# A change to a kernel

A Trainium2 kernel in raw Bass. Each change is traced through the code before it is run; then its result is given, and at the end why.

## The inputs

From the reference program:

~~~python
D_MODEL = 1024
BATCH = 1
SEQ = 512
DEPTH = 2
GRID_W = 64
Q_BLOCK = 128
ROPE_THETA = 10000.0
EPS = 1e-6
GQA_HEADS = 8
GQA_KV_HEADS = 2
GQA_GROUP = GQA_HEADS // GQA_KV_HEADS
GQA_HEAD_DIM = 64
GQA_WIDTH = GQA_HEADS * GQA_HEAD_DIM
GQA_KV_WIDTH = GQA_KV_HEADS * GQA_HEAD_DIM
MLA_HEADS = 8
MLA_Q_RANK = 256
MLA_KV_RANK = 128
MLA_NOPE_DIM = 64
MLA_ROPE_DIM = 32
MLA_V_DIM = 64
MLA_QK_DIM = MLA_NOPE_DIM + MLA_ROPE_DIM
MLA_WIDTH = MLA_HEADS * MLA_V_DIM
MIX_WIDTH = GQA_WIDTH + MLA_WIDTH
IN_SIZES = (GQA_WIDTH, GQA_KV_WIDTH, GQA_KV_WIDTH, MLA_Q_RANK, MLA_KV_RANK + MLA_ROPE_DIM)
IN_WIDTH = sum(IN_SIZES)
IN_OFFSETS = tuple(int(v) for v in np.cumsum(IN_SIZES)[:-1])
MEM_TOKENS = 256
MEM_HEADS = 4
MEM_HEAD_DIM = 128
MEM_WIDTH = MEM_HEADS * MEM_HEAD_DIM
N_EXPERTS = 16
EXPERT_FF = 512
EC_CAPACITY_FACTOR = 2
CHUNK = 64
D_MIX = D_MODEL
A_WIDTH = D_MIX // 4
A_HEADS = 4
A_HEAD_DIM = A_WIDTH // A_HEADS
A_BLOCK = 128
POOL_WINDOWS = (2, 4, 8, 16)
def setup_inputs(seed=0):
    out = dict(first_inputs(seed))
    for name, value in second_inputs(seed + 1).items():
        if name != "x":
            out[name + "_2"] = value
    return out
def setup_inputs(seed=0):
    import zlib
    import numpy as np
    out = dict(_drawn_inputs(seed))
    spreads = {}
    factors = {'ln_mem': 7.04, 'ln_mem_kv': 4.555, 'a_vnorm_g_2': 4.468, 'conv_b_2': 2.714}
    for name, (base, spread) in spreads.items():
        noise = np.random.default_rng([zlib.crc32(name.encode()), seed]).standard_normal(out[name].shape)
        drawn = base * np.exp(spread * noise) if base else spread * noise
        out[name] = __import__('jax').numpy.asarray(drawn.astype(out[name].dtype))
    for name, factor in factors.items():
        out[name] = (out[name] * factor).astype(out[name].dtype)
    return out
~~~

## The kernel

This version passes the check below. Parts that the changes do not touch are left out, as marked.

~~~python
from contextlib import ExitStack
import concourse.bass as bass
from concourse import mybir
F32 = mybir.dt.float32
F32R = mybir.dt.float32r
ALU = mybir.AluOpType
ACT = mybir.ActivationFunctionType
AX = mybir.AxisListType
EPS = 1e-6
KB = 1024
NT = 4
D = 1024
# ... lines 13 to 34 left out
    def __init__(self, sem, step=1):
        self.sem, self.step, self.n, self.val, self.strict = sem, step, 0, {}, False
    def mark(self, *keys):
        self.n += self.step
        for k in keys:
            self.val[k] = self.n
        return self.sem, self.step
    def point(self, *key):
        self.val[key] = self.n
    def at(self, *key):
        assert not self.strict or key in self.val, key
        return self.sem, self.val.get(key, 0)
    def free(self, b, n):
        return self.sem, self.val.get(("free", b, n), 0)
class Queue:
    def __init__(self, eng):
        self.eng, self.seen = eng, {}
    def wait_ge(self, sem, value):
        if self.seen.get(id(sem), 0) < value:
            self.eng.wait_ge(sem, value)
            self.seen[id(sem)] = value
class Dry:
    def same(self, *a, **k):
        return self
    matmul = transpose = activation = tensor_tensor = tensor_scalar = scalar_tensor_tensor = same
    tensor_copy = tensor_reduce = reciprocal = max = match_replace = tensor_tensor_scan = same
    memset = dma_start = indirect_dma_start = wait_ge = then_inc = same
SEQ = dict(mix=(4, 0, 1, 2, 3, 5, 6, 7), mem=(0, 1, 2, 3))
POS = {kind: {p: i for i, p in enumerate(seq)} for kind, seq in SEQ.items()}
ROUTE = (37, FIRST2 - 1)
# ... lines 65 to 71 stand in the diff
OSQ_SUM = {3: (0, 3), 6: (4, 6), 7: (7, None)}
def place(i):
    if N1 <= i < N1 + 3:
        return NS + i - N1
    return i if i < N1 else (i - 3) % NS
class Order:
    def __init__(self):
        self.steps, self.later, self.last = [], [], []
        self.banks = [dict(i=i, held=False, since=0, n=0) for i in range(8)]
        self.turn = 0
        self.cur = self.loaded = self.split = 0
        self.limit = NCH
        self.rel = set()
        self.held = None
        self.sbank = {}
        self.rb = []
    def do(self, *step):
        self.steps.append(step)
    def take(self):
        b = min((b for b in self.banks if not b["held"]), key=lambda b: b["since"])
        b["held"] = True
        b["n"] += 1
        return b["i"], b["n"] - 1
    def drop(self, u):
        b = self.banks[u[0]]
        assert b["held"] and b["n"] - 1 == u[1]
        self.turn += 1
        b["held"], b["since"] = False, self.turn
    def tick(self):
        now, self.later = self.later, []
# ... lines 102 to 109 left out
    def load(self, after=None):
# ... lines 111 to 169 left out
    def tm(self, src, K, ntile, out, before={}):
# ... lines 171 to 188 left out
    def om(self, src, K, h, out, before={}):
# ... lines 190 to 216 left out
    def scale(self, ns, between=lambda: None):
# ... lines 218 to 229 left out
    def head(self, ns, s, scaled=True):
        two = [(self.chunk(), self.take()) for _ in range(2)]
# ... lines 232 to 243 left out
        self.scale(ns, third)
# ... lines 245 to 248 left out
    def spread(self, l, tile, then):
# ... lines 250 to 256 left out
        def rows():
            rb, past = self.rb.pop(0)
            self.do("rows", l, tile, rb, past)
# ... lines 260 to 265 left out
        self.later.append(rows)
# ... lines 267 to 342 left out
    def mixer(self, l):
# ... lines 344 to 355 left out
        def lat(name, tiles):
            def st1():
                u = self.take()
                self.do("stat", l, name, u)
                self.drop(u)
                def fin(b2):
                    self.do("lat", l, name, b2)
                    self.drop(b2)
                self.spread(l, name, fin)
            self.later.append(st1)
        proj("c0")
        proj("c1")
        i, u = self.chunk(), self.take()
        self.do("kraw", l, i, u)
        self.rel.add(i)
        lat("cq", ("c0", "c1"))
        proj("ckv")
        self.do("kscale", l, u)
        self.drop(u)
        self.later.append(lambda: lat("ck", ("ckv",)))
        def head_tile(tile):
            proj(tile)
            self.tick()
            def st1():
                u = self.take()
                self.do("stat", l, tile, u)
                self.drop(u)
                def st2(b2):
                    self.do("head_norm", l, tile, b2)
                    self.drop(b2)
# ... lines 386 to 391 stand in the diff
                    else:
                        self.later.append(st3)
                self.spread(l, tile, st2)
            self.later.append(st1)
        head_tile("k")
        u = self.take()
        self.do("ksum", l, u)
        self.do("krope", l, u)
        self.drop(u)
        for t in ("q0", "q1", "q2", "q3"):
            head_tile(t)
        i, u = self.fm(s, ns)
        self.do("vT", l, u, i)
        self.drop(u)
        self.do("point", "hdone", l)
        self.do("mk_rope", l, 0)
        self.tick()
        def turn_v():
            u = self.take()
            self.do("turn_v", l, u)
            self.drop(u)
        self.later.append(turn_v)
        i0, i1 = self.chunk(1), self.chunk(1)
        for t in range(6):
            u = self.take()
            self.do("mq" if t > 1 else "mqr", l, t - 2 if t > 1 else t, u, i0, i1)
            self.drop(u)
            if t in (1, 3, 5):
                self.tick()
            if t == 1:
                self.do("mqr_out", l, 0)
        self.rel |= {i0, i1}
        i = self.chunk(0)
        for p in range(4):
            u = self.take()
            self.do("mk", l, p, u, i)
            self.drop(u)
        self.tick()
        for p in range(1, 4):
            self.do("mk_rope", l, p)
        for m in range(NT):
            u = self.take()
            self.do("vm", l, m, u, i)
            self.drop(u)
        self.rel.add(i)
        self.do("point", "latent", l)
        def between(n):
            j, r = divmod(n - 1, 8)
# ... lines 440 to 450 stand in the diff
                self.do("mqr_out", l, 1)
            if n in halves:
                self.do("whi_half", l, self.split, halves[n])
            if n - 1 in halves:
                self.half_split(l, halves[n - 1])
        halves = {42: 0, 46: 1, 50: 0, 54: 1}
        self.attention("mix", l, 8, 2, 512, between)
        self.do("point", "attended", l)
        self.do("mem_load", l)
        def rows():
            self.tick()
            self.do("mem_rows", l)
        self.om(("y", l), 8, 0, self.residual(3 * l + 1), {(0, 1): self.tick, 1: self.tick, (1, 2): rows, 3: self.flush})
        self.om(("y", l), 8, 1, self.residual(3 * l + 1),
                {c: lambda c=c: self.feat(("memkv", l), 2, 4 * c - 4) for c in (1, 2)})
    def memory(self, l):
        self.do("point", "memory", l)
        self.do("early", l)
        self.limit = self.cur + (17 - NK1 if l else 17)
        ns = 3 * l + 1
        def key(j):
            i, u = self.fm(("memkv", l), None, 256)
            self.do("mem_k", l, j, u, i)
            self.drop(u)
        def nstat():
            u = self.take()
            self.do("nstat", ns, u)
            self.drop(u)
        def nturn():
            u = self.take()
# ... lines 481 to 487 left out
        else:
            key(0)
            key(1)
            self.scale(ns, keys)
# ... lines 492 to 951 left out
def f(ap):
    return ap.bitcast(F32)
class Layout:
    def __init__(self, nc, ps, dram):
        self.ps, self.dram = ps, dram
        n = [0]
        def at(name, off, shape, dt=F32):
            n[0] += 1
            return nc.alloc_sbuf_tensor_at(f"{name}_{n[0]}", shape, dt, offset=B0 + off)
# ... lines 961 to 979 left out
        self.st = at("st", oc, [128, 256])
# ... lines 981 to 1005 left out
        self.one = c0[:, C_ONE:C_ONE + 1]
# ... lines 1007 to 1012 left out
        self.qs = [A(f"qs{i}", (16 + 2 * i if i < 4 else 2 * i) * KB, [128, 512], F32R) for i in range(8)]
        self.kh = [A(f"kh{i}", (4, 24)[i] * KB, [128, 512], F32R) for i in range(2)]
        self.kl = [A(f"kl{i}", (6, 26)[i] * KB, [128, 512], F32R) for i in range(2)]
# ... lines 1016 to 1023 left out
        self.raw = [at(f"raw{i}", o, [128, 512]) for i, o in enumerate(slot[:3] + [OA, OA + 2 * KB])]
        self.sq = [at(f"sq{i}", o + 2 * KB, [128, 512]) for i, o in enumerate(slot)]
        self.osq = [self.raw[0], self.sq[0], self.raw[1], self.sq[1]]
# ... lines 1027 to 1118 left out
            self.acts["inner", l] = acts_of(self.inh, self.inl, 22)
    def pair(self, kind, l, p, h):
        if kind == "mem":
            return [(self.qT[:, p, :], self.kT[:, p, :])], lambda kt: self.mV[:, kt, 128 * p:128 * p + 128]
        if p < 4:
            q, j = self.qs[2 * p + h], p // 2
            return [(q, self.kh[j][:, :]), (q, self.kl[j][:, :])], lambda kt: self.vg[:, kt, 64 * j:64 * j + 64]
        j = 2 * (p - 4) + h
        return [(self.mq[:, j, :], self.mk[:, j, :])], lambda kt: self.vm[:, kt, 64 * j:64 * j + 64]
    def latq(self, t):
        return (t[:, 0:512].rearrange("p (h c) -> p h c", h=8), t[:, 512:768].rearrange("p (h c) -> p h c", h=8))
    def latq_in(self, t):
        x = t[:, :].rearrange("p (h c) -> p h c", h=8)
        return x[:, :, 0:64], x[:, :, 64:96]
    def expert(self, l, i):
        wg, wu, wd = self.dram["wg"], self.dram["wu"], self.dram["wd"]
        if i < 16:
            j, r = 0, i
        elif i < 184:
            j, r = divmod(i - 16, 24)
            j += r < 16
        if i >= 160:
            j, r = (6, i - 144) if i < 168 else (7, i - 168)
        if r < 16:
            kc, s, e = r // 4, r // 2 % 2, r % 2
            return (wg, wu)[s][l, 2 * j + e, kc * 256:(kc + 1) * 256, :].rearrange("(p k) n -> p (k n)", p=128)
        k, e = divmod(r - 16, 2)
        return wd[l, 2 * j + e, k * 128:(k + 1) * 128, :]
SLOT = dict(c0=0, c1=1, ckv=2, k=3, q0=4, q1=0, q2=1, q3=2)
STAT = dict(cq=(("c0", "c1"), 16, 1, 1.0 / 256), ck=(("ckv",), 20, 1, 1.0 / 128), k=(("k",), 24, 2, 1.0 / 64))
# ... lines 1149 to 1155 stand in the diff
VEC0 = {"mix": "ln_mix", "memkv": "ln_mem_kv", "mem": "ln_mem", "moe": "ln_ffn"}
SRC = {0: ("mix", 0), 1: ("mem", 0), 2: ("moe", 0), 3: ("mix", 1), 4: ("mem", 1), 5: ("moe", 1), 6: ("mix2", 0),
       7: ("ffn", 0), 8: ("mix2", 1), 9: ("ffn", 1)}
ROWS = {ns: 8 if ns == 6 else 0 for ns in range(10)}
def gain(M, s, l, k):
    if (s, l) == ("mix2", 0):
        return M.lng1[:, k:k + 1]
    if s in VEC0:
        c = l * NV1 + V1[VEC0[s]][0] + k
    else:
        c = 2 * NV1 + l * NV2 + V2[{"mix2": "norm1", "ffn": "norm2"}[s]][0] + k
    return M.vecs[:, c:c + 1]
def vec1(M, l, n, k=0):
    c = l * NV1 + V1[n][0] + k
    return M.vecs[:, c:c + 1]
def vec2(M, l, n, k=0):
    c = 2 * NV1 + l * NV2 + V2[n][0] + k
    return M.vecs[:, c:c + 1]
def all_before(q, S, *point):
    q.wait_ge(*S.pe.at("point", *point))
    q.wait_ge(*S.act.at("point", *point))
    q.wait_ge(*S.dve.at("point", *point))
    q.wait_ge(*S.pool.at("point", *point))
def pe_program(eng, S, M, steps):
    q, pe = Queue(eng), eng
    def claim(u):
        b, n = u
        if n:
            q.wait_ge(*S.act.free(b, n - 1))
            q.wait_ge(*S.dve.free(b, n - 1))
# ... lines 1186 to 1198 left out
    for name, *a in steps:
# ... lines 1200 to 1258 left out
        elif name == "nturn":
# ... lines 1260 to 1267 left out
            for m in range(NT):
                t = pe.transpose(o[:, m * 128:(m + 1) * 128], M.st[:, c + m:c + m + 1].to_broadcast([128, 128]), M.ident)
# ... lines 1270 to 1347 left out
        elif name == "stat":
            l, tile, u = a
            tiles, col, n, mul = STAT[tile]
            o = claim(u)
            for m in range(NT):
                for i, x in enumerate(tiles):
                    q.wait_ge(*S.act.at("proj", l, x))
                    t = pe.matmul(o[:, m * n:(m + 1) * n], M.sq[SLOT[x]][:, m * 128:(m + 1) * 128],
                                  M.one if n == 1 else M.b64, start=i == 0, stop=i == len(tiles) - 1)
            t.then_inc(*S.pe.mark(("stat", l, tile)))
        elif name == "turned":
# ... lines 1359 to 1362 left out
            else:
                q.wait_ge(*(S.act if tile in HEADS else S.dve).at("rows", l, tile))
                r = M.tmp[4 + rb] if rb < 2 else M.t2[2]
            for m in range(NT):
                c = COL[tile][0] + m
                x = M.st[:, c:c + 1].to_broadcast([128, 128]) if rb is None else r[:, m * 128:(m + 1) * 128]
# ... lines 1369 to 1413 left out
        elif name == "scores":
# ... lines 1415 to 1420 left out
            if p < 4:
                q.wait_ge(*S.dup[p // 2].at("dup", l))
                q.wait_ge(*S.pool.at("heads", l, f"q{p}", h))
# ... lines 1424 to 1706 left out
def act_program(eng, S, M, steps):
# ... lines 1708 to 1710 left out
    for name, *a in steps:
# ... lines 1712 to 1718 left out
        elif name == "x_sq":
            m, = a
            q.wait_ge(*S.x_in[m].at("x_in"))
            ac.activation(M.xsq[:, m, :], M.xn[:, m, :], ACT.Square, scale=1.0 / 32.0,
# ... lines 1723 to 1728 left out
        elif name == "prep":
# ... lines 1730 to 1732 left out
            if src[0] != "moe":
                q.wait_ge(*S.vec.at("vec"))
                copy(M.acts[src][k][0], M.x[:, k, :], ("hi", src, k), scale=gain(M, *src, k))
# ... lines 1736 to 1765 left out
        elif name == "feat":
# ... lines 1767 to 1771 left out
            for k, u in enumerate(us, k0):
                q.wait_ge(*S.pe.at("feat", s, l, k))
                copy(M.acts[s, l][k][0][:, 0:N], M.ps[u[0]][:, 0:N], ("hi", (s, l), k), scale=gain(M, s, l, k))
                if l == 0:
                    q.wait_ge(*S.pe.at("osum", l, 7))
                    q.wait_ge(*S.dve.at("y", l, 0, 3))
                    copy(M.mT1[:, k, :], M.ps[u[0]][:, 0:N], ("feat_ahead", k), scale=gain(M, s, 1, k))
        elif name == "close":
# ... lines 1780 to 1782 left out
            ac.activation(b[:, :], M.xt[:, m, h * 512:(h + 1) * 512], ACT.Square, scale=1.0 / 32.0,
                          accum_out=M.st[:, 4 * h + m:4 * h + m + 1]).then_inc(
                *S.act.mark(("ss", 10, m, h), ("free",) + u))
        elif name == "final":
            m, = a
            q.wait_ge(*S.pool.at("scale", 10, m))
            q.wait_ge(*S.dve.at("closed", m))
            q.wait_ge(*S.pe.at("point", "closing", m))
            copy(M.xn[:, m, 0:512], M.xt[:, m, 0:512], ("final", m), scale=M.st[:, 8 + m:9 + m])
        elif name == "xt":
            m, half, u = a
            q.wait_ge(*S.pe.at("xt", m, half))
            copy(M.xt[:, m, half * 512:half * 512 + 512], M.ps[u[0]][:, :], ("xt", m, half), ("free",) + u)
        elif name == "proj":
            l, tile, u, i = a
            s = SLOT[tile]
            q.wait_ge(*S.dve.at("rs", i))
            past = {"q1": "cq", "q2": "cq", "q3": "ck"}.get(tile)
            if past:
                q.wait_ge(*S.dve.at("lat", l, past))
                q.wait_ge(*S.pe.at("stat", l, past))
            copy(M.raw[s][:, :], M.ps[u[0]][:, :], ("raw", l, tile))
            copy(M.sq[s][:, :], M.ps[u[0]][:, :], ("proj", l, tile), ("free",) + u, f=ACT.Square)
        elif name == "lat":
            l, t, u = a
            for i, tile in enumerate(STAT[t][0]):
                q.wait_ge(*S.dve.at("lat", l, t, i))
                hi = (M.cqh if t == "cq" else M.ckh)[:, i, :]
                copy(hi, M.tmp[i][:, :], ("hi", (t, l), i))
        elif name == "rows":
            l, tile, rb, past = a
            if tile not in HEADS:
                continue
            col, n = COL[tile]
            q.wait_ge(*S.pool.at("pow", l, tile))
# ... lines 1818 to 1824 stand in the diff
                continue
            q.wait_ge(*S.dve.at("head_rot", l, tile))
            r = slice(64 * g, 64 * g + 64)
            if tile == "k":
                copy(M.kh[g][r, :], M.raw[SLOT[tile]][r, :], ("kh", l, g), scale=64 ** -0.5)
            else:
                copy(M.qs[2 * int(tile[1]) + g][r, :], M.raw[SLOT[tile]][r, :], ("qh", l, tile, g), ("heads", l, tile, g))
        elif name == "vT":
            l, u, i = a
            q.wait_ge(*S.dve.at("rs", i))
            copy(M.PT["mix"][0][:, 0, :], M.ps[u[0]][:, :], ("vT", l), ("free",) + u)
        elif name == "turn_v":
            l, u = a
            q.wait_ge(*S.pe.at("turn_v", l))
            copy(M.vg[:, :, :], M.ps[u[0]][:, :].rearrange("p (m v) -> p m v", m=4), ("vg", l), ("free",) + u)
        elif name == "mq":
            l, p, u, i0, i1 = a
            q.wait_ge(*S.pe.at("mq", l, p))
            copy(M.mq[0:64, 2 * p, :], M.ps[u[0]][0:64, :], ("mq", l, p), ("free",) + u, scale=96 ** -0.5)
        elif name == "mk":
            l, p, u, i = a
            q.wait_ge(*S.pe.at("mk", l, p))
            copy(M.mk[0:64, 2 * p, :], M.ps[u[0]][0:64, :], ("mk", l, p), ("free",) + u)
        elif name == "vm":
            l, m, u, i = a
            q.wait_ge(*S.pe.at("vm", l, m))
            for t in ("k", "q0"):
                q.wait_ge(*S.dve.at("head_rot", l, t))
            copy(M.vm[:, m, :], M.ps[u[0]][:, :], ("vm", l, m), ("free",) + u)
        elif name == "scores":
# ... lines 1855 to 1874 left out
            if g >= len(PT):
                q.wait_ge(*S.pe.at("values", kind, l, SEQ[kind][(g - len(PT)) // NHEAD[kind]]))
            elif kind == "mix" and g == 2:
                q.wait_ge(*S.pe.at("point", "latent", l))
                q.wait_ge(*S.pool.at("point", "latent", l))
                for m in range(4):
                    q.wait_ge(*S.mk[m].at("mk", l))
            elif kind == "mix" and g in (1, 3):
                q.wait_ge(*S.mqr[g // 2].at("mqr", l))
            copy(PT[g % len(PT)][:, :, qt * 128:(qt + 1) * 128],
                 M.ps[u[0]][:, 0:NKEY[kind]].rearrange("p (k q) -> p k q", k=KT), ("PT", kind, l, n), ("free",) + u)
        elif name == "mscores":
            l, d, u = a
            c = 64 + 8 * (d % 4)
            q.wait_ge(*S.dve.at("mng", l, d))
            if d > 1:
                q.wait_ge(*S.pe.at("mturn", l, d - 2))
            for i in range(2):
                copy(M.Pr["mem"][d % 2][:, i, :], M.ps[u[0]][:, i * 256:(i + 1) * 256], ("mexp", l, d), ("free",) + u,
                     f=ACT.Exp, bias=M.st[:, c + i:c + 1 + i],
                     accum_out=M.st[:, c + 4 + i:c + 5 + i])
        elif name == "mturn":
            l, d, u = a
            p, qd = divmod(d, 2)
            q.wait_ge(*S.pe.at("mturn", l, d))
            if p > 2:
                q.wait_ge(*S.pe.at("values", "mem", l, p - 3))
            copy(M.PT["mem"][p % 3][:, :, qd * 256:(qd + 1) * 256], M.ps[u[0]][:, :].rearrange("p (k q) -> p k q", k=2),
                 ("PT", "mem", l, d), ("free",) + u)
        elif name == "att_copy":
# ... lines 1905 to 1911 stand in the diff
            kind, l, p, u = a
            if kind == "mem":
                q.wait_ge(*S.pe.at("values", kind, l, p))
                q.wait_ge(*S.pe.at("point", "memory", l))
                copy(M.moh[:, p, :], M.ps[u[0]][:, :], ("hi", ("mo", l), p))
                continue
            if p == 7:
                q.wait_ge(*S.dve.at("oT", l, p))
                q.wait_ge(*S.pool.at("osq_add", l, OSQ_PAST[p]))
                copy(M.osq[OSQ[p]][:, :], M.oT[:, POS["mix"][p], :], ("osq", l, p), f=ACT.Square)
        elif name == "orow":
            l, g, u = a
            if g == 0:
                q.wait_ge(*S.pe.at("turned", l, "o0"))
                q.wait_ge(*S.pool.at("heads", l, "q3"))
                copy(M.raw[2][:, :], M.ps[u[0]][:, :], ("orow", l), ("free",) + u)
        elif name == "y":
            l, g, j, u = a
            q.wait_ge(*S.dve.at("y", l, g, j))
            q.wait_ge(*S.pe.at("point", "latent", l))
            q.wait_ge(*S.pe.at("values", "mix", l, 4 * g + 3))
            copy((M.y1h if g else M.ygh)[:, j, :], M.tmp[j % 2][:, :], ("hi", ("y", l), 4 * g + j))
        elif name == "mem_rows":
            l, = a
            for m in range(2):
                q.wait_ge(*S.mem_in[m].at("mem", l))
                ac.activation(M.mj[:, m, :], M.mx[:, m, :], ACT.Square, scale=1.0 / 32.0,
                              accum_out=M.st[:, 12 + m:13 + m]).then_inc(*S.act.mark(("mj", l, m)))
        elif name == "mem_k":
            l, j, u, i = a
# ... lines 1942 to 1948 left out
        elif name == "mem_q":
            l, j, u, i = a
            q.wait_ge(*S.dve.at("rs", i))
            copy(M.qT[:, j, :], M.ps[u[0]][:, :], ("mem_q", l, j), ("free",) + u, scale=128 ** -0.5)
# ... lines 1953 to 1983 left out
        elif name == "gx":
# ... lines 1985 to 1987 left out
            for k, u in enumerate(us):
                q.wait_ge(*S.pe.at("gx", l, k))
                copy(M.xin[:, k, :], M.ps[u[0]][:, 0:128], ("gx", l, k), ("free",) + u,
                     scale=M.gperm[:, 8 * l + k:8 * l + k + 1])
        elif name == "xT":
# ... lines 1993 to 1997 left out
            for i in range(2 if j == 0 and h == 0 else 0, 4):
                k = 4 * h + i
                copy(M.xin[:, k, :], M.ps[u[0]][:, i * 128:(i + 1) * 128],
                     *((("xin", l, j, h), ("free",) + u) if i == 3 else ()), scale=M.gperm[:, 8 * l + k:8 * l + k + 1])
        elif name == "act":
# ... lines 2003 to 2007 left out
            copy(M.th[:, :], M.ps[G[0]][:, :], ("th", l, j), f=ACT.Tanh, scale=M.st[:, 168 + j:169 + j])
# ... lines 2009 to 2016 left out
        elif name == "yout":
# ... lines 2018 to 2022 left out
            copy(M.Yh[:, h * 512:(h + 1) * 512], M.ps[u[0]][:, :], ("Yh", l, j, h),
                 scale=M.st[:, 160 + j:161 + j])
# ... lines 2025 to 2038 left out
        elif name == "blend":
            l, j, u = a
            q.wait_ge(*S.pe.at("blend", l, j))
            copy(M.xb[j][:, 16:528], M.ps[u[0]][:, :], ("blend", l, j), ("free",) + u, scale=vec2(M, l, "b_scale", j))
        elif name == "V2":
# ... lines 2044 to 2046 left out
            copy(M.V[:, m, :], M.ps[u[0]][:, :], ("V2", l, m), ("free",) + u, scale=M.st[:, c:c + 1])
# ... lines 2048 to 2079 left out
        elif name == "silu_g":
            l, j, u, i = a
            q.wait_ge(*S.dve.at("rs", i))
            copy(M.g[:, j, :], M.ps[u[0]][:, :], ("tanh_g", l, j), f=ACT.Tanh, scale=0.5)
# ... lines 2084 to 2089 left out
        elif name == "conv":
# ... lines 2091 to 2098 left out
            copy(M.t3[s + c][:, :], M.ps[u[0]][:, :], ("conv", l, j, c), f=ACT.Identity, bias=vec2(M, l, "conv_b", t),
                 scale=vec2(M, l, "conv_w", 88 + t))
        elif name == "taps":
            l, j, c, u = a
            if c == 0:
                s = 3 * (j % 2)
                q.wait_ge(*S.dve.at("conv", l, j, 0))
                copy(M.t3[s + 2][:, :], M.t3[s][:, :], ("tanh_f", l, j), f=ACT.Tanh, scale=0.5)
# ... lines 2107 to 2110 left out
def pool_program(eng, S, M, steps):
    q, gp = Queue(eng), eng
    def after_own():
        if S.pool.n:
            q.wait_ge(S.pool.sem, S.pool.n)
    def power(o, n, *keys):
        after_own()
        gp.tensor_tensor(o, o, M.mhalf[:, 0:n], ALU.pow).then_inc(*S.pool.mark(*keys))
    q.wait_ge(*S.c0.at("c0"))
    q.wait_ge(*S.vec.at("vec"))
    for name, *a in steps:
        if name == "point":
            S.pool.point("point", *a)
        elif name == "closed":
# ... lines 2125 to 2128 left out
            gp.tensor_scalar(o, o, EPS, None, ALU.add).then_inc(*S.pool.mark(("closed", m)))
        elif name == "final":
            m, = a
            q.wait_ge(*S.dve.at("ss", 10, m))
            power(M.st[:, 8 + m:9 + m], 1, ("scale", 10, m))
        elif name == "prep":
# ... lines 2135 to 2137 left out
            q.wait_ge(*S.act.at("nsq", ns, k))
            if k == 1:
                q.wait_ge(*S.act.at("nsq", ns, 0))
            after_own()
            gp.tensor_tensor(M.nacc[:, :], (M.nsq[0] if k == 1 else M.nacc)[:, :], M.nsq[k % 2][:, :], ALU.add).then_inc(
                *S.pool.mark(("nacc", ns, k)))
        elif name == "nstat0":
            q.wait_ge(*S.dve.at("nstat", 0))
            power(M.st[:, 0:4], 4, ("npow", 0))
        elif name == "nstat":
            ns, u = a
            q.wait_ge(*S.dve.at("nstat", ns))
            power(M.st[:, 0:4], 4, ("npow", ns))
        elif name == "nstat6":
            for part, c in ((0, 0), (1, 4)):
                q.wait_ge(*S.dve.at("nstat6", part))
                power(M.st[:, c:c + 4], 4, ("npow6", part))
        elif name == "stat":
            l, tile, u = a
            q.wait_ge(*S.dve.at("stat", l, tile))
            col, n = COL[tile]
            power(M.st[:, col:col + NT * n], NT * n, ("pow", l, tile))
        elif name == "att_out":
            kind, l, p, u = a
            if kind == "mem" or p == 7:
                continue
            q.wait_ge(*S.dve.at("oT", l, p))
            after_own()
            o = M.oT[:, POS["mix"][p], :]
            gp.tensor_tensor(M.osq[OSQ[p]][:, :], o, o, ALU.mult).then_inc(*S.pool.mark(("osq", l, p)))
# ... lines 2168 to 2178 stand in the diff
            after_own()
            x = M.osq[OSQ[OSQ_ADD[p]]][:, :]
            gp.tensor_tensor(x, x, M.osq[OSQ[p]][:, :], ALU.add).then_inc(*S.pool.mark(("osq_add", l, p)))
        elif name == "oscale":
            l, g, u = a
            q.wait_ge(*S.dve.at("oscale", l, g))
            power(M.st[:, 16 + 4 * g:20 + 4 * g], 4, ("pow", l, "o%d" % g))
        elif name == "head_rot":
            l, tile = a
            q.wait_ge(*S.dve.at("head_norm", l, tile))
            q.wait_ge(*S.rope.at("rope", l))
# ... lines 2190 to 2195 stand in the diff
            l, g, j, u = a
            if g == 0:
                q.wait_ge(*S.act.at("hi", ("y", l), j))
                after_own()
                gp.tensor_tensor(M.ygl[:, j, :], M.tmp[j % 2][:, :], f(M.ygh[:, j, :]), ALU.subtract).then_inc(
                    *S.pool.mark(("lo", ("y", l), j)))
        elif name == "mem_rows":
            l, = a
            for m in range(2):
                c = M.st[:, 12 + m:13 + m]
                q.wait_ge(*S.act.at("mj", l, m))
                after_own()
                gp.tensor_scalar(c, c, EPS, None, ALU.add).then_inc(*S.pool.mark())
                power(c, 1, ("mem_scale", l, m))
        elif name == "softmax0":
            l, u = a
            all_before(q, S, "moe", l)
            after_own()
            gp.memset(M.ones[:, :], 1.0).then_inc(*S.pool.mark(("ones", l)))
        elif name == "fetch":
            l, j = a
            q.wait_ge(*S.dve.at("idx", l, j))
            for m in range(NT):
                q.wait_ge(*S.xrow[m].at("xrow", l))
            if j:
                q.wait_ge(*S.pe.at("xT", l, j - 1, 1))
            q.wait_ge(*S.act.at("xg", l, NT - 1))
            gp.indirect_dma_start(M.xr[:, :], None, M.dram["xrow"][l][:, :],
                                  bass.IndirectOffsetOnAxis(M.idx[:, j:j + 1], 0)).then_inc(
                *S.xr.mark(("xr", l, j)))
        elif name == "m2_zero":
            l, = a
            q.wait_ge(*S.pe.at("nturn", 6 + 2 * l, int(l == 0)))
            for t in M.xb + M.ps2:
                after_own()
                gp.memset(t[:, 0:16], 0.0).then_inc(*S.pool.mark(("edges", l)))
# ... lines 2232 to 2234 left out
            gp.memset(M.sg[64:128, :, 0:64], 0.0).then_inc(*S.pool.mark(("sg_zero", l)))
# ... lines 2236 to 2243 left out
def sp_program(eng, S, M, steps):
    q, sp = Queue(eng), eng
    for name, *a in steps:
# ... lines 2247 to 2266 left out
        elif name == "mem_load":
# ... lines 2268 to 2272 left out
            if l == 0:
                for i in range(2):
                    c = i * NV1 + V1["ln_ffn"][0]
                    for half in range(2):
                        for k in range(2):
                            r, col = slice(64 * half, 64 * half + 64), 8 * i + k
                            sp.dma_start(M.gperm[r, col:col + 7:2], M.dram["vecs"][k::2, c + half:c + half + 7:2],
# ... lines 2280 to 2286 left out
                    r = slice(32 * g + 16 * h, 32 * g + 16 * h + 16)
                    sp.dma_start(M.sin4[r, :], M.dram["rope1"][2][112 - 16 * h:128 - 16 * h, :]).then_inc(
                        *S.sines.mark(("sines", l)))
        elif name == "krope":
            l = a[0]
            q.wait_ge(*S.dve.at("krope", l))
            for h in range(2):
                o, r = slice(96 + 16 * h, 112 + 16 * h), slice(80 - 16 * h, 96 - 16 * h)
                sp.dma_start(M.krope[o, :], M.krope[r, :]).then_inc(*S.kswap.mark(("krope", l)))
        elif name == "mqr_out":
            l, t = a
            q.wait_ge(*S.dve.at("mqr", l, t))
            for g in range(4):
                r = slice(32 * g, 32 * g + 32)
                sp.dma_start(M.mq[64:96, 4 * t + g, :], M.lc[t][r, :]).then_inc(*S.mqr[t].mark(("mqr", l)))
                sp.dma_start(M.mq[96:128, 4 * t + g, :], M.ls[t][r, :]).then_inc(*S.mqr[t].mark(("mqr", l)))
        elif name == "mk_rope":
            l, p = a
            q.wait_ge(*S.kswap.at("krope", l))
            q.wait_ge(*S.dve.at("krope", l))
            q.wait_ge(*S.pe.at("point", "hdone", l))
            sp.dma_start(M.mk[64:128, 2 * p:2 * p + 2, :],
                         M.krope[64:128, :].unsqueeze(1).to_broadcast([64, 2, 512])).then_inc(*S.mk[p].mark(("mk", l)))
        elif name == "head_swap":
            l, tile = a
            i, s = HEADS.index(tile), SLOT[tile]
            q.wait_ge(*S.dve.at("head_norm", l, tile))
            if i > 1:
                q.wait_ge(*S.dve.at("head_rot", l, HEADS[i - 2]))
            for r, o in QUARTERS:
                sp.dma_start(M.sq[s][r, :], M.raw[s][o, :]).then_inc(*S.swap[i % 2].mark(("head", l, tile)))
# ... lines 2318 to 2325 stand in the diff
            l, n = a
            x = (M.k if n % 2 else M.q)[:, n // 2, :]
            q.wait_ge(*S.act.at("qk", l, n))
            if n > 1:
                q.wait_ge(*S.dve.at("rot2", l, n - 2))
            for r, o in QUARTERS:
                sp.dma_start(M.rt[n % 2][r, :], x[o, :]).then_inc(*S.swap[n % 2].mark(("qk", l, n)))
        elif name == "early":
            l, = a
            all_before(q, S, "memory", l)
            for j in range(NK1):
                if l:
                    sp.dma_start(M.kT[:, j, :], M.dram["kmem"][:, 256 * j:256 * j + 256]).then_inc(
                        *S.key_in.mark(("keys",)))
                else:
                    sp.dma_start(M.kw[j][:, :], M.dram["wpk"][AHEAD[j]]).then_inc(*S.key_w[j].mark(("key_w",)))
            for i in (0, 1, 2, 9, 10, 11, 12) if l else (0, 12):
                sp.dma_start(M.slots[l][i][:, :], M.expert(l, i)).then_inc(*S.slot[i].mark(("e", l, i)))
        elif name == "key_ahead":
            j, u = a
            q.wait_ge(*S.act.at("key_ahead", j))
            sp.dma_start(M.dram["kmem"][:, 256 * j:256 * j + 256], M.kw[j][:, 0:256]).then_inc(
                *S.key_out[j].mark(("key_out",)))
        elif name == "eload":
            l, i, after = a
            if after[0] == "keys_ahead":
                q.wait_ge(*S.pe.at("key_ahead", NK1 - 1))
            elif after[0] == "key_out":
                q.wait_ge(*S.key_out[after[1]].at("key_out"))
                if after[1] == NK1 - 1:
# ... lines 2356 to 2405 left out
def dve_program(eng, S, M, steps):
# ... lines 2407 to 2416 left out
    def after_own():
        q.wait_ge(S.dve.sem, S.dve.n)
# ... lines 2419 to 2431 left out
    for name, *a in steps:
# ... lines 2433 to 2442 left out
        elif name == "low":
# ... lines 2444 to 2449 left out
            stt(lo, M.x[:, k, :], gain(M, *src, k), f(hi), ALU.mult, ALU.subtract, ("lo", src, k))
        elif name == "rs":
            ns, i, u, rows = a
            b = M.ps[u[0]][0:rows, :]
            q.wait_ge(*S.pe.at("fm", i))
            q.wait_ge(*S.act.at("R", ns, 0))
            tt(b, b, M.R[ns][0:rows, :], ALU.mult, ("rs", i))
# ... lines 2457 to 2485 left out
        elif name == "wlo":
# ... lines 2487 to 2493 left out
            if i in LATQ:
                w, x, h = M.latq(M.wlo[i % NW]), M.latq_in(M.stage[i % NSTAGE]), M.latq(M.whi[i % NW])
                ve.tensor_tensor(w[0], x[0], f(h[0]), ALU.subtract).then_inc(*S.wlo.mark())
                ve.tensor_tensor(w[1], x[1], f(h[1]), ALU.subtract).then_inc(*S.wlo.mark(("w", i)))
                continue
            ve.tensor_tensor(M.wlo[i % NW][:, :], M.stage[i % NSTAGE][:, :], f(M.whi[i % NW][:, :]),
                             ALU.subtract).then_inc(*S.wlo.mark(("w", i)))
        elif name in ("wroute", "wkrope"):
# ... lines 2502 to 2505 left out
            ve.tensor_tensor(M.wrt[i % NW][:, :].rearrange("p (k e) -> p k e", k=8),
                             M.stage[i % NSTAGE][:, :].rearrange("p (k e) -> p k e", k=8)[:, :, 0:32],
                             M.vecs[:, c:c + 8].unsqueeze(2).to_broadcast([128, 8, 32]),
                             ALU.mult).then_inc(*S.wlo.mark(("w", i)))
        elif name == "wlo_half":
# ... lines 2511 to 2513 left out
            ve.tensor_tensor(M.wlo[i % NW][:, c], M.stage[i % NSTAGE][:, c], f(M.whi[i % NW][:, c]),
                             ALU.subtract).then_inc(*S.wlo.mark(("w", i, h), ("w", i)))
        elif name == "feat":
            (s, l), us, ntile, k0 = a
            N = ntile * 128
            for k, u in enumerate(us, k0):
# ... lines 2520 to 2523 left out
                stt(lo[:, 0:N], M.ps[u[0]][:, 0:N], gain(M, s, l, k), f(hi[:, 0:N]), ALU.mult, ALU.subtract,
# ... lines 2525 to 2549 left out
        elif name == "stat":
            l, tile, u = a
            tiles, col, n, mul = STAT[tile]
            q.wait_ge(*S.pe.at("stat", l, tile))
            ts(M.st[:, col:col + NT * n], M.ps[u[0]][:, 0:NT * n], mul, ALU.mult, ("stat", l, tile), ("free",) + u, s2=EPS,
# ... lines 2555 to 2561 left out
        elif name == "rows":
# ... lines 2563 to 2565 left out
            col, n = COL[tile]
# ... lines 2567 to 2570 left out
            ve.tensor_copy(r[:, :].rearrange("p (a f) -> p a f", a=NT * n),
                           M.st[:, col:col + NT * n].unsqueeze(2).to_broadcast([128, NT * n, 128 // n])).then_inc(
                *S.dve.mark(("rows", l, tile)))
        elif name == "lat":
# ... lines 2575 to 2577 left out
            for i, tile in enumerate(tiles):
                q.wait_ge(*S.act.at("raw", l, tile))
# ... lines 2580 to 2585 left out
                stt(M.tmp[i][:, :], M.raw[SLOT[tile]][:, :], vec1(M, l, "mla_q" if t == "cq" else "mla_kv", i),
# ... lines 2587 to 2589 left out
                tt(lo, M.tmp[i][:, :], f(hi), ALU.subtract, ("lo", (t, l), i))
# ... lines 2591 to 2595 left out
        elif name == "krope":
# ... lines 2597 to 2603 left out
            tt(M.krope[64:96, :], M.krope[64:96, :], M.tmp[3][64:96, :], ALU.subtract, ("krope", l))
        elif name == "head_norm":
            l, tile, u = a
            q.wait_ge(*S.pe.at("turned", l, tile))
            q.wait_ge(*S.act.at("raw", l, tile))
            r = M.raw[SLOT[tile]][:, :]
            stt(r, r, vec1(M, l, "kn" if tile == "k" else "qn"), M.ps[u[0]][:, :], ALU.mult, ALU.mult,
                ("head_norm", l, tile), ("free",) + u)
        elif name == "head_rot":
            l, tile = a
            s = SLOT[tile]
# ... lines 2615 to 2621 left out
            tt(M.raw[s][:, :], M.tmp[3][:, :], M.sq[s][:, :], ALU.add, ("head_rot", l, tile))
        elif name == "head_lo":
            l, tile, g = a
            if tile in POOL_HEADS:
                continue
            r, o = slice(64 * g, 64 * g + 64), slice(64 - 64 * g, 128 - 64 * g)
            if tile == "k":
                q.wait_ge(*S.act.at("kh", l, g))
                stt(M.kl[g][r, :], M.raw[SLOT[tile]][r, :], 64 ** -0.5, f(M.kh[g][r, :]), ALU.mult, ALU.subtract,
                    ("heads", l, tile), ("kl", l, g))
                continue
            y = M.qs[2 * int(tile[1]) + g]
            q.wait_ge(*S.act.at("qh", l, tile, g))
            tt(y[o, :], M.raw[SLOT[tile]][r, :], f(y[r, :]), ALU.subtract, ("heads", l, tile), ("heads", l, tile, g))
# ... lines 2636 to 2687 left out
        elif name == "sums":
# ... lines 2689 to 2695 left out
            ve.tensor_copy(M.tmp[4 + i % 2][:, :].rearrange("p (m h f) -> p m h f", m=NT, h=2),
                           r.rearrange("p (h m) -> p m h", h=2).unsqueeze(3).to_broadcast([128, NT, 2, 64])).then_inc(
                *S.dve.mark(("sums", l, i)))
        elif name == "att_out":
# ... lines 2700 to 2705 left out
            if kind == "mem":
                q.wait_ge(*S.act.at("hi", ("mo", l), p))
                tt(M.mol[:, p, :], M.ps[u[0]][:, :], f(M.moh[:, p, :]), ALU.subtract, ("lo", ("mo", l), p), ("free",) + u)
        elif name == "y":
            l, g, j, u = a
            i = 4 * g + j
            if g == 0:
                q.wait_ge(*S.act.at("orow", l))
                rs = M.raw[2][:, :]
# ... lines 2715 to 2732 left out
            if g == 1:
                q.wait_ge(*S.act.at("hi", ("y", l), i))
                tt(M.y1l[:, j, :], M.tmp[j % 2][:, :], f(M.y1h[:, j, :]), ALU.subtract, ("lo", ("y", l), i))
        elif name == "mem_rows":
# ... lines 2737 to 2740 left out
            if l == 0:
                ve.tensor_tensor_scan(M.identr[:, :], M.one.to_broadcast([128, 128]), M.ident, 0.0, ALU.mult, ALU.add).then_inc(
# ... lines 2743 to 2746 left out
                stt(M.token[:, :], M.iota[:, 0:4], 128.0, M.st[:, 255:256].to_broadcast([128, 4]), ALU.mult, ALU.subtract)
        elif name == "softmax0":
# ... lines 2749 to 2754 left out
            tt(M.lg[:, :, :], v, M.st[:, 16:20].unsqueeze(2).to_broadcast([128, 4, 16]), ALU.subtract, ("free",) + u)
            after_own()
            q.wait_ge(*S.pool.at("npow", 3 * l + 2))
            tt(M.lg[:, :, :], M.lg[:, :, :], M.st[:, 0:4].unsqueeze(2).to_broadcast([128, 4, 16]), ALU.mult, ("lg", l))
            ve.tensor_tensor_scan(M.upto[:, :], M.one.to_broadcast([128, 128]), M.ident, 0.0, ALU.mult, ALU.add).then_inc(
                *S.dve.mark(("upto", l)))
        elif name == "softmax1":
# ... lines 2762 to 2767 left out
            tt(M.aff[:, :, :], M.lg[:, :, :], M.st[:, 24:28].unsqueeze(2).to_broadcast([128, 4, 16]), ALU.mult, ("aff", l))
        elif name == "topk":
# ... lines 2770 to 2782 left out
            rs = M.st[:, 0:4].unsqueeze(2).to_broadcast([128, 4, 8])
# ... lines 2784 to 2788 left out
            ve.tensor_copy(M.affr[:, :, :, 6:8], M.token[:, :].unsqueeze(2).unsqueeze(3).to_broadcast([128, 4, 8, 2])).then_inc(
                *S.dve.mark())
            q.wait_ge(*S.dve.at("mask", l))
            tt(ap[:, :, :, 1], aff, f(ap[:, :, :, 0]), ALU.subtract)
            stt(M.affr[:, :, :, 5], rs, 0.5, f(M.affr[:, :, :, 4]), ALU.mult, ALU.subtract, ("affr", l))
# ... lines 2794 to 2798 left out
        elif name == "select":
# ... lines 2800 to 2803 left out
            for m in range(NT):
                pb = M.posT[:, m, 2 * j:2 * j + 2].unsqueeze(2).to_broadcast([128, 2, 64])
                r = slice(j % 2 * 128, j % 2 * 128 + 128)
                tt(M.Sel[:, m, r].rearrange("p (e s) -> p e s", e=2), pb,
                   M.iota.unsqueeze(1).to_broadcast([128, 2, 64]), ALU.is_equal, ("select", l, j, m))
# ... lines 2809 to 2821 left out
        elif name == "selT":
            l, j = a
            if j == 0:
# ... lines 2825 to 2829 left out
                tt(M.row[:, :, :], M.iota.unsqueeze(1).to_broadcast([128, 8, 64]),
                   M.st[:, 192:200].unsqueeze(2).to_broadcast([128, 8, 64]), ALU.add)
# ... lines 2832 to 2846 left out
        elif name == "yout":
# ... lines 2848 to 2854 left out
            stt(M.Yl[:, o], M.ps[u[0]][:, :], M.st[:, 160 + j:161 + j], f(M.Yh[:, o]), ALU.mult,
                ALU.subtract, ("Yl", l, j, h), ("free",) + u)
# ... lines 2857 to 2865 left out
        elif name == "g_mix":
# ... lines 2867 to 2869 left out
            stt(M.v[:, j, :].rearrange("p (m t) -> p m t", m=4), M.ps[u[0]][:, :].rearrange("p (m t) -> p m t", m=4),
                vec2(M, l, "a_vnorm", j), M.bias[:, j, :].unsqueeze(1).to_broadcast([128, 4, 128]), ALU.mult, ALU.add,
                ("g_mix", l, j), ("free",) + u)
        elif name == "means":
# ... lines 2874 to 2898 left out
            tt(c[:, W], c[:, W], X[:, W], ALU.subtract, ("means", l, j))
# ... lines 2900 to 2921 left out
        elif name == "V2":
# ... lines 2923 to 2928 left out
            stt(V, s.unsqueeze(2).to_broadcast([128, 8, 64]), -1.0 / 64, V, ALU.mult, ALU.add, ("centred", l, m))
# ... lines 2930 to 2944 left out
        elif name == "part":
# ... lines 2946 to 2950 left out
            tt(M.y2l[n][:, :], x, f(M.y2h[n][:, :]), ALU.subtract, ("lo", ("y2", l), n))
# ... lines 2952 to 2976 left out
        elif name == "inlow":
# ... lines 2978 to 2981 left out
            tt(M.inl[:, j, :], cg, f(M.inh[:, j, :]), ALU.subtract, ("lo", ("inner", l), j))
# ... lines 2983 to 2993 left out
        elif name == "final":
            m, = a
            q.wait_ge(*S.pool.at("scale", 10, m))
# ... lines 2997 to 3007 left out
        S = Semaphores(signal)
        ps = [ctx.enter_context(nc.psum_tensor(f"ps{i}", [128, 512], F32)) for i in range(8)]
        M = Layout(nc, ps, dict(x=x_in, mem=mem_in, wpk=wpk, wg=wg, wu=wu, wd=wd, vecs=vecs_in, c0=c0_in, rope1=rope1_in,
                                rope2=rope2_in, dtab=dtab_in, pool=pool_in, sgu=sgu_in, fing=fing_in, out=out,
                                kmem=nc.dram_tensor("kmem", (128, 256 * NK1), F32, kind="Internal").ap(),
                                xrow=[nc.dram_tensor(f"xrow{l}", (512, D), F32, kind="Internal").ap() for l in range(2)]))
# ... lines 3014 to 3035 left out
class Semaphores:
    def __init__(self, signal):
# ... lines 3038 to 3054 left out
        self.dup = [signal(f"key_dup{g}", 16) for g in range(2)]
# ... lines 3056 to 3059 left out
def _consts(np):
# ... lines 3061 to 3074 left out
    def axial(rot):
        ad = rot // 2
        inv = (np.float32(10000.0) ** (-np.arange(0, ad, 2, dtype=np.float32) / np.float32(ad))).astype(np.float32)
        row, col = (t // 64).astype(np.float32), (t % 64).astype(np.float32)
        return np.concatenate([row[:, None] * inv, col[:, None] * inv], axis=1).astype(np.float32)
# ... lines 3080 to 3108 left out
    I = {k: np.asarray(v) for k, v in inputs.items()}
# ... lines 3110 to 3185 left out
~~~

## The check

Each version is built for the chip and then run in the instruction-level simulator with its race detector on. The run must end, and the outputs must be finite and agree with the reference within bounds. A version can fail by a data race, a semaphore race, a deadlock, NaN or inf, wrong values, a read of memory that it has not written, or a refusal by the build. The simulator fills memory that was never written with NaN and refuses most reads of bytes that still belong to an earlier tile.

## Change 1, to the kernel above

~~~diff
--- before.py
+++ after.py
@@ -65,7 +65,7 @@
 LATQ = (10, 11, 48, 49)
 KROPE = (3, 41)
 DVE_TURN = (1, 3)
-EARLY = {2: ("k", 0), 3: ("k", 0), 4: ("q0", 0), 5: ("q0", 1), 6: ("k", 1), 7: ("k", 1)}
+EARLY = {0: ("k", 0), 1: ("k", 1), 2: ("q0", 0), 3: ("q0", 1)}
 OSQ = {4: 0, 0: 1, 1: 2, 2: 3, 3: 2, 5: 3, 6: 2, 7: 3}
 OSQ_PAST = {3: 1, 5: 2, 6: 3, 7: 5}
 OSQ_ADD = {1: 0, 2: 0, 3: 0, 5: 4, 6: 4}
@@ -386,6 +386,9 @@
                     self.do("head_swap", l, tile)
                     def st3():
                         self.do("head_rot", l, tile)
+                        if tile == "q2":
+                            for g in range(2):
+                                self.do("head_lo", l, "k", g)
                     if tile == "q3":
                         self.last.append(lambda: self.last.append(lambda: self.last.append(
                             lambda: self.last.append(lambda: self.last.append(st3)))))
@@ -440,11 +443,9 @@
             if n in EARLY:
                 tile, g = EARLY[n]
                 if tile == "k":
-                    self.do(("head_hi", "head_lo")[n % 2], l, tile, g)
+                    self.do("key_dup", l, g)
                 else:
                     self.do("head_lo", l, tile, g)
-                if tile == "k" and n % 2:
-                    self.do("key_dup", l, g)
             elif 0 < j < 4 and r < 4:
                 self.do(("head_hi", "head_lo")[r % 2], l, "q%d" % j, r // 2)
             if n == 2:
@@ -1149,7 +1150,7 @@
 STAT |= {f"q{j}": ((f"q{j}",), 32 + 8 * j, 2, 1.0 / 64) for j in range(4)}
 COL = {n: s[1:3] for n, s in STAT.items()} | {"o0": (16, 1), "o1": (20, 1)} | {f"r{p}": (32, 2) for p in range(4)}
 HEADS = ("k", "q0", "q1", "q2", "q3")
-POOL_HEADS = ("q0", "q1", "q2", "q3")
+POOL_HEADS = ("k", "q0", "q1", "q2", "q3")
 QUARTERS = [(slice(32 * i, 32 * i + 32), slice(32 * (i ^ 1), 32 * (i ^ 1) + 32)) for i in range(4)]
 NHEAD = dict(mix=2, mem=1)
 NKEY = dict(mix=512, mem=256)
@@ -1818,7 +1819,8 @@
             if past:
                 q.wait_ge(*S.pe.at("turned", *past))
             copy(M.tmp[4 + rb][:, :].rearrange("p (a f) -> p a f", a=NT * n),
-                 M.st[:, col:col + NT * n].unsqueeze(2).to_broadcast([128, NT * n, 128 // n]), ("rows", l, tile))
+                 M.st[:, col:col + NT * n].unsqueeze(2).to_broadcast([128, NT * n, 128 // n]), ("rows", l, tile),
+                 scale=64 ** -0.5 if tile == "k" else 1.0)
         elif name == "head_hi":
             l, tile, g = a
             if tile in POOL_HEADS:
@@ -1905,7 +1907,7 @@
             l, p, u = a
             q.wait_ge(*S.pe.at("values", "mix", l, p))
             if p in (4, 0):
-                q.wait_ge(*S.dve.at("heads", l, "k"))
+                q.wait_ge(*S.pool.at("heads", l, "k"))
                 q.wait_ge(*S.pool.at("heads", l, "q0"))
             copy(M.oT[:, POS["mix"][p], :], M.ps[u[0]][:, :], ("oU", l, p), ("free",) + u)
         elif name == "att_out":
@@ -2168,11 +2170,12 @@
         elif name == "head_lo" and a[1] in POOL_HEADS:
             l, tile, g = a
             r, o = slice(64 * g, 64 * g + 64), slice(64 - 64 * g, 128 - 64 * g)
-            x, y = M.raw[SLOT[tile]][r, :], M.qs[2 * int(tile[1]) + g]
+            x, y = M.raw[SLOT[tile]][r, :], M.kh[g] if tile == "k" else M.qs[2 * int(tile[1]) + g]
+            z = M.kl[g][r, :] if tile == "k" else y[o, :]
             q.wait_ge(*S.dve.at("head_rot", l, tile))
             gp.tensor_scalar(y[r, :], x, 1.0, None, ALU.mult).then_inc(*S.pool.mark())
             after_own()
-            gp.tensor_tensor(y[o, :], x, f(y[r, :]), ALU.subtract).then_inc(
+            gp.tensor_tensor(z, x, f(y[r, :]), ALU.subtract).then_inc(
                 *S.pool.mark(("heads", l, tile), ("heads", l, tile, g)))
         elif name == "osq_add":
             l, p = a
@@ -2190,6 +2193,7 @@
             i = HEADS.index(tile)
             if i:
                 q.wait_ge(*S.dve.at("head_rot", l, HEADS[i - 1]))
+            after_own()
             gp.tensor_tensor(M.tmp[3][:, :], M.raw[SLOT[tile]][:, :], M.cosg[:, :], ALU.mult).then_inc(
                 *S.pool.mark(("head_cos", l, tile)))
         elif name == "y":
@@ -2318,8 +2322,7 @@
         elif name == "key_dup":
             l, g = a
             r, o = slice(64 * g, 64 * g + 64), slice(64 - 64 * g, 128 - 64 * g)
-            q.wait_ge(*S.act.at("kh", l, g))
-            q.wait_ge(*S.dve.at("kl", l, g))
+            q.wait_ge(*S.pool.at("heads", l, "k", g))
             for t in (M.kh, M.kl):
                 sp.dma_start(f(t[g][o, :]), f(t[g][r, :])).then_inc(*S.dup[g].mark(("dup", l)))
         elif name == "swap2":
~~~

### Trace

**Step 1. The hunks.**
- H1: `EARLY` becomes slots 0 to 3: k/0, k/1, q0/0, q0/1.
- H2: `st3` of tile q2 adds `head_lo` for k, g = 0, 1, after `head_rot` q2.
- H3: `between` issues only `key_dup` for k; `head_hi` k disappears.
- H4: "k" joins `POOL_HEADS`.
- H5: ScalarE `rows` gains `scale=64 ** -0.5` for k, into `tmp[4 + rb]`.
- H6: `att_copy` waits on `S.pool` ("heads", l, "k") instead of `S.dve`.
- H7: Pool `head_lo` writes `kh[g][r]` and `kl[g][r]` from `raw[3][r]`.
- H8: `after_own()` before Pool's `head_cos` product into `tmp[3]`.
- H9: `key_dup` waits on `S.pool` ("heads", l, "k", g).

**Step 2. Values (H5, H7).** `rows` broadcasts the statistic of k; TensorE turns it; `head_norm` multiplies `raw[3]` by it. Rotation is linear, so `raw[3]` after `head_rot` carries 0.125, an exact power of two. Pool writes hi with factor 1.0 and lo = x − hi. The scale is applied once: ScalarE `head_hi` and DVE `head_lo` both `continue` for k now. For other tiles `scale=1.0` changes nothing.

**Step 3. Operands.** For k, `x`, `y[r, :]` and `z` all start at partition 64g: g = 0 covers 0 to 63, g = 1 covers 64 to 127. All are SBUF. `kh` and `kl` are F32R, the dtype of `qs`, which this branch already writes with the same two instructions. `after_own()` sits between the write of `y[r]` and its read. Legal.

**Step 4. Marks (H6, H9).** Pool marks ("heads", l, "k") and ("heads", l, "k", g) on the subtract, which itself follows the hi write through `after_own()`. So `key_dup` g sees both `kh[g][r]` and `kl[g][r]` complete. ("heads", l, "k") keeps the value of g = 1, the later mark. The marks "kh" and "kl" vanish; their printed waiters were `key_dup` and DVE `head_lo`, both changed or skipped. `scores` with p < 4 waits `S.dup[p // 2]`, marked twice by 16 each, as before.

**Step 5. When q2's `st3` runs.** Each stage is one `tick`. `head_tile` calls `proj`, `tick`, then queues st1; `spread` queues `rows`; the lines 260 to 265 that lead to `then` are left out. Reading one tick per stage (stat, rows, norm, rot): k is queued before the tick of q0 (T1). T1 to T4 are the ticks in q0 to q3, T5 follows `mk_rope` 0, T6 to T8 are `mq` t = 1, 3, 5, T9 follows `mk`. k: stat T1, rot T4. q2 is queued after T3: stat T4, rows T5, norm T6, rot T7. If `spread` takes one more stage, T8. Either way the new `head_lo` k stands inside the `mq` loop, after point "hdone" and before point "latent". In the passing version the writes of `kh` and `kl` stood in the attention phase, after "latent". They move earlier by a whole phase.

**Step 6. Where `kh` and `kl` live.** `kh[0]` is at 4 KiB, `kl[0]` at 6 KiB, `kh[1]` at 24 KiB, `kl[1]` at 26 KiB of area A, each 512 × 4 = 2048 bytes. `raw[3]` is at `OA` and `raw[4]` at `OA + 2 KB`, so area A from 0 to 4 KiB if `A` adds `OA`. `kh[0]` begins directly after; no overlap with the source. `qs` occupy 8 to 24 KiB. The layout is placed by hand with aliases.

**Step 7. Does an earlier tenant of 4 to 8 KiB or 24 to 28 KiB still have readers at T7?** The only wait of the new writes is `S.dve.at("head_rot", l, "k")`, plus queue position behind Pool's `head_cos` q2, which waits DVE `head_norm` q2 and `head_rot` q1. `head_norm` q2 waits TensorE `turned` q2, which at T6 stands after `vT` and after "hdone", so the last projection reads of the mixer activations were issued before a matmul or transpose whose completion is observed. The Trainium skill, page "PSUM — Partial Sum Buffer", states that matmuls start and complete in program order. Tenants that only TensorE reads, and only up to "hdone", are therefore released. Tenants alive later (`sq[3]`, `sq[4]`, `cqh`, `ckh`, `krope`, `lc`, `ls`) have offsets in left-out lines. `sq[SLOT["k"]]` is read last by `head_rot` k, which the new code waits for. `sq[SLOT["q0"]]` is read last by DVE `head_rot` q0; Pool's `head_cos` q1 waits that mark earlier in the queue. If these two are the tenants at 4 to 8 KiB, both are released. The tenant at 24 to 28 KiB is not printed.

**Step 8. The same question for `key_dup` (H1, H3).** It writes the other half `o` at n = 0 and 1 rather than 3 and 7. Its waits shrink from ScalarE "kh" and DVE "kl" to one Pool mark. Dropped with them: the implicit order behind ScalarE's `mq`, `mk`, `vm` copies and DVE's latent steps. The halves written belong to the buffers of step 7, so the same unseen tenants decide. Whether `between` is called with n = 0 is in the left-out `attention`; with n = 0, `divmod(-1, 8)` gives j = −1, and the `EARLY` branch is taken first. A missing call would leave ("dup", l) unmarked on `dup[0]`; the printed lines neither show nor exclude it.

**Step 9. Source `raw[3]` overwritten?** The `vm` copy waits DVE `head_rot` of k and q0, yet `att_copy` p in (4, 0) waits "heads" of both, so `oT` is the later tenant of `raw[3]`, `raw[4]`, and H6 keeps that order. Why does `vm` wait on `head_rot` k and q0? What those rotations read last is `sq[3]` and `sq[4]`, while `raw[3]` and `raw[4]` were read after `vm` in the passing code. So `vm` aliases `sq[3]`, `sq[4]`, not `raw`. This corrects step 7: those two are not the tenants under `kh[0]`, since `vm` (4 × 512 × 4 = 8 KiB) lives through attention beside `kh`. `raw[3]` stays intact for Pool.

**Step 10. H8 and neighbours.** Pool order: `head_cos` q2, hi/lo g = 0, hi/lo g = 1, later `head_cos` q3. The hi write of g = 1 follows the subtract of g = 0 without a wait, but touches `kh[1]` and other partitions. The added `after_own()` matters for `head_cos` after other Pool work and waits only for earlier own instructions; `if S.pool.n` guards zero. It cannot block.

**Step 11. Cycles.** Pool's new wait, `head_rot` k, was issued at T4. `key_dup` waits a Pool mark from T7. q0's `head_lo` at n = 2, 3 waits `head_rot` q0 only and writes `qs[0]`, `qs[1]` two slots earlier, still after "latent" in step order; `scores` p = 0 comes 8 slots in and waits its marks. `head_cos` q3 is delayed by four instructions, nothing more. No cycle appears.

**Step 12. Weighing.** No printed line yields a certain fault. The riskiest access is Pool's write of `kh[1]`, `kl[1]` during the `mq` loop; it is closed against projection-phase readers by the chain `head_cos` q2 → `head_norm` q2 → `turned` q2, which lies past "hdone". An unprinted later tenant would give a data race. A pass is forecast, with that race as the main alternative.

Verdict before the run: it passes the check (chance of passing: 62 in 100).

### Result

The version passed the check.

## Why change 1 passed

A near version failed with a data race:

~~~text
RaceCondition: Serialization hazard (Pool instruction with Q7 core 0 reading SBUF partitions 64-79 then Pool instruction with Q7 core 4 reading SBUF partitions 64-79): the earlier instruction is Pool instruction #21 and engine Pool is only synchronized with Pool instructions through #20 when the current instruction issues; two Q7 cores both reading, or both writing, the same 16 SBUF partitions at the same time can corrupt data and hang the Pool engine (seen on trn2 hardware). Make the Pool engine wait for the earlier instruction's completion before it issues the current one.
Earlier instruction:
[cut]
~~~

From that version to this one:

~~~diff
--- before.py
+++ after.py
@@ -2194,4 +2194,5 @@
             if i:
                 q.wait_ge(*S.dve.at("head_rot", l, HEADS[i - 1]))
+            after_own()
             gp.tensor_tensor(M.tmp[3][:, :], M.raw[SLOT[tile]][:, :], M.cosg[:, :], ALU.mult).then_inc(
                 *S.pool.mark(("head_cos", l, tile)))
~~~

The weak place is Pool's own queue. Pool's `head_lo` for g = 1 reads `M.raw[SLOT[tile]][r, :]` with r = 64 to 127. Q7 cores count from the operand's start partition, so core 0 reads partitions 64-79 there. The `head_rot` product `gp.tensor_tensor(M.tmp[3][:, :], M.raw[SLOT[tile]][:, :], M.cosg[:, :], ALU.mult)` starts at 0, so core 4 reads 64-79. The near version's message names that pair of cores and gives the rule: two cores both reading the same 16 partitions can corrupt data and hang Pool on trn2. The Trainium skill, page "GPSIMD Engine Reference", states that consecutive Pool instructions are no barrier between cores.

The later instruction is likely q3's product. The earlier, #21, is likely the closing subtract of a g = 1 `head_lo`: the `after_own()` before it explains synchronization through #20. Whether its tile is k, now issued after q2's `head_rot`, or q0, moved to n = 3, is cut from the message. The product's other waits are on `S.dve` and `S.rope`, and they did not cover #21.

The added `after_own()` holds the product until every earlier Pool instruction completes. The passing kernel lacked it and was likely protected by order: k was not on Pool, and q0's g = 1 stood at n = 5. A chip run: not run.

The trace in hindsight. The forecast rested on steps 7 and 12, which ranked tenants under `kh` and `kl` as the main risk. Step 10 reached the deciding line but only noted that `after_own()` "matters for `head_cos` after other Pool work". It compared partitions for the two k halves and never for a subtract starting at 64 followed by a product starting at 0, so the real hazard went unnamed. Steps 5 (ticks per stage), 6 (`A` adding `OA`), 7 and 9 (aliases), 8 (a call with n = 0) and 11 (the slot of p = 0) rested on left-out lines. The pass settles, in the simulator, that the earlier `kh`, `kl` and `key_dup` writes race with no tenant.

To carry over. When work on a partition slice is added to Pool or moved in its queue, compare the start partitions of each Pool instruction and the later ones that issue before Pool is synchronized with it. Where both read, or both write, the same partitions from different starts, the later one needs a wait on the earlier one's completion, even if they share no tensor.
